# Last-round gather of expert value rows for the gathered tokens, with `v_raw` as a second spare destination in the expert stage

A Trainium2 kernel in raw Bass, reviewed for correctness before it was run.

## The reference

~~~python
import numpy as np
import jax, jax.numpy as jnp
from jax import lax
D_MODEL = 1024
BATCH = 1
SEQ = 512
DEPTH = 1
GRID_W = 64
MIX_WIDTH = D_MODEL
NA_HEADS = 8
NA_WIDTH = MIX_WIDTH // 2
NA_HEAD_DIM = NA_WIDTH // NA_HEADS
NA_WIN_ROWS = 8
NA_WIN_COLS = 16
HG_HEADS = 4
HG_WIDTH = MIX_WIDTH // 4
HG_VAL_DIM = HG_WIDTH // HG_HEADS
HG_KEY_DIM = 64
HG_KWIDTH = HG_HEADS * HG_KEY_DIM
HG_CHUNK = 64
MEM_TOKENS = 256
MEM_HEADS = 4
MEM_WIDTH = MIX_WIDTH // 4
MEM_HEAD_DIM = MEM_WIDTH // MEM_HEADS
IN_SPLITS = (NA_WIDTH, NA_WIDTH, NA_WIDTH,
             HG_KWIDTH, HG_KWIDTH, HG_KWIDTH,
             HG_WIDTH, HG_WIDTH,
             MEM_WIDTH)
IN_WIDTH = sum(IN_SPLITS)
PEER_HEADS = 8
PEER_NKEYS = 128
PEER_TOPK = 16
PEER_QDIM = 256
N_EXPERTS = PEER_NKEYS * PEER_NKEYS
PEER_BLOCK = 128
RMS_EPS = 1e-6
kernel_name = 'hybrid_natten_hgrn2_memxattn_peer_encoder'
def _rms_normalize(x):
    xf = x.astype(jnp.float32)
    return xf * lax.rsqrt(jnp.mean(xf * xf, axis=-1, keepdims=True) + RMS_EPS)
def rmsnorm(x, g):
    return (_rms_normalize(x) * g.astype(jnp.float32)).astype(x.dtype)
def neighbourhood_attention(q, k, v, rpb):
    B, T, H, Dh = q.shape
    rows = T // GRID_W
    wr = min(NA_WIN_ROWS, rows)
    wc = NA_WIN_COLS
    cols = np.arange(GRID_W)
    c0 = np.clip(cols - wc // 2, 0, GRID_W - wc)
    col_idx = c0[:, None] + np.arange(wc)[None, :]
    dc = col_idx - cols[:, None] + (NA_WIN_COLS - 1)
    bias_c = rpb[:, :, dc]
    qg = q.reshape(B, rows, GRID_W, H, Dh)
    kg = k.reshape(B, rows, GRID_W, H, Dh)
    vg = v.reshape(B, rows, GRID_W, H, Dh)
    scale = Dh ** -0.5
    def one_row(r):
        rs = jnp.clip(r - wr // 2, 0, rows - wr)
        kb = lax.dynamic_slice_in_dim(kg, rs, wr, axis=1)
        vb = lax.dynamic_slice_in_dim(vg, rs, wr, axis=1)
        kw = kb[:, :, col_idx]
        vw = vb[:, :, col_idx]
        qr = lax.dynamic_index_in_dim(qg, r, axis=1, keepdims=False)
        dr = rs + jnp.arange(wr) - r + (NA_WIN_ROWS - 1)
        bias = jnp.take(bias_c, dr, axis=1).transpose(0, 2, 1, 3)
        s = jnp.einsum('bqhd,brqjhd->bhqrj', qr, kw) * scale + bias[None].astype(qr.dtype)
        p = jax.nn.softmax(s.reshape(B, H, GRID_W, wr * wc).astype(jnp.float32), axis=-1)
        p = p.reshape(B, H, GRID_W, wr, wc).astype(v.dtype)
        return jnp.einsum('bhqrj,brqjhd->bqhd', p, vw)
    out = lax.map(one_row, jnp.arange(rows))
    return out.transpose(1, 0, 2, 3, 4).reshape(B, T, H * Dh)
def hgrn2_scan(q, k, v, log_f):
    B, T, H, K = q.shape
    V = v.shape[-1]
    n = T // HG_CHUNK
    def to_chunks(a):
        return a.reshape(B, n, HG_CHUNK, H, a.shape[-1]).transpose(1, 0, 2, 3, 4)
    causal_in_chunk = jnp.tril(jnp.ones((HG_CHUNK, HG_CHUNK), dtype=bool))[None, :, :, None, None]
    def step(S, inp):
        qc, kc, vc, lc = inp
        b = jnp.cumsum(lc, axis=1)
        o_inter = jnp.einsum('bthk,bhkv->bthv', qc * jnp.exp(b), S)
        d = b[:, :, None] - b[:, None]
        decay = jnp.exp(jnp.where(causal_in_chunk, d, -jnp.inf))
        A = jnp.einsum('bthk,bshk,btshk->bhts', qc, kc, decay)
        o = o_inter + jnp.einsum('bhts,bshv->bthv', A, vc)
        b_last = b[:, -1]
        S = jnp.exp(b_last)[..., None] * S + jnp.einsum(
            'bshk,bshv->bhkv', kc * jnp.exp(b_last[:, None] - b), vc)
        return S, o
    S0 = jnp.zeros((B, H, K, V), jnp.float32)
    _, o = lax.scan(step, S0, (to_chunks(q), to_chunks(k), to_chunks(v), to_chunks(log_f)))
    return o.transpose(1, 0, 2, 3, 4).reshape(B, T, H, V)
def hgrn2_bidirectional(q, i, f_pre_fwd, f_pre_bwd, lb_fwd, lb_bwd):
    B, T, _ = q.shape
    qh = q.astype(jnp.float32).reshape(B, T, HG_HEADS, HG_KEY_DIM)
    vh = i.astype(jnp.float32).reshape(B, T, HG_HEADS, HG_VAL_DIM)
    def gates(f_pre, lb):
        f = lb + (1.0 - lb) * jax.nn.sigmoid(f_pre.astype(jnp.float32))
        f = f.reshape(B, T, HG_HEADS, HG_KEY_DIM)
        return 1.0 - f, jnp.log(f)
    kf, lf = gates(f_pre_fwd, lb_fwd)
    kb, lbk = gates(f_pre_bwd, lb_bwd)
    o_fwd = hgrn2_scan(qh, kf, vh, lf)
    flip = lambda a: a[:, ::-1]
    o_bwd = flip(hgrn2_scan(flip(qh), flip(kb), flip(vh), flip(lbk)))
    return o_fwd + o_bwd
def memory_cross_attention(mq, mem_n, w_kv):
    B, T, _ = mq.shape
    M = mem_n.shape[1]
    kv = mem_n @ w_kv
    mk, mv = jnp.split(kv, 2, axis=-1)
    qh = mq.reshape(B, T, MEM_HEADS, MEM_HEAD_DIM)
    mk = mk.reshape(B, M, MEM_HEADS, MEM_HEAD_DIM)
    mv = mv.reshape(B, M, MEM_HEADS, MEM_HEAD_DIM)
    s = jnp.einsum('bthd,bmhd->bhtm', qh, mk) * (MEM_HEAD_DIM ** -0.5)
    p = jax.nn.softmax(s.astype(jnp.float32), axis=-1).astype(mv.dtype)
    return jnp.einsum('bhtm,bmhd->bthd', p, mv).reshape(B, T, MEM_WIDTH)
def peer_ffn(h, w_query, sub_keys, u, v):
    B, T, D = h.shape
    qp = (h @ w_query).reshape(B, T, PEER_HEADS, 2, PEER_QDIM // 2)
    s = jnp.einsum('bthcd,hcnd->bthcn', qp, sub_keys).astype(jnp.float32)
    top_s, top_i = lax.top_k(s, PEER_TOPK)
    cand_s = top_s[..., 0, :, None] + top_s[..., 1, None, :]
    cand_i = top_i[..., 0, :, None] * PEER_NKEYS + top_i[..., 1, None, :]
    cand_s = cand_s.reshape(B, T, PEER_HEADS, PEER_TOPK * PEER_TOPK)
    cand_i = cand_i.reshape(B, T, PEER_HEADS, PEER_TOPK * PEER_TOPK)
    best_s, pos = lax.top_k(cand_s, PEER_TOPK)
    eidx = jnp.take_along_axis(cand_i, pos, axis=-1)
    gate = jax.nn.softmax(best_s, axis=-1)
    nb = (B * T) // PEER_BLOCK
    E = PEER_HEADS * PEER_TOPK
    xb = h.reshape(nb, PEER_BLOCK, D)
    ib = eidx.reshape(nb, PEER_BLOCK, E)
    gb = gate.reshape(nb, PEER_BLOCK, E).astype(h.dtype)
    def block(args):
        xt, it, gt = args
        ue = u[it]
        ve = v[it]
        a = jax.nn.gelu(jnp.einsum('nd,ned->ne', xt, ue), approximate=False)
        return jnp.einsum('ne,ned->nd', a * gt, ve)
    return lax.map(block, (xb, ib, gb)).reshape(B, T, D)
def setup_inputs(seed: int = 0) -> dict:
    key = jax.random.key(seed)
    ks = jax.random.split(key, 16)
    nrm = lambda k, shape, scale: jax.random.normal(k, shape, jnp.float32) * scale
    return {
        'x': nrm(ks[0], (BATCH, SEQ, D_MODEL), 1.0),
        'mem': nrm(ks[1], (BATCH, MEM_TOKENS, D_MODEL), 1.0),
        'attn_norm_g': 1.0 + nrm(ks[2], (DEPTH, D_MODEL), 0.02),
        'w_in': nrm(ks[3], (DEPTH, D_MODEL, IN_WIDTH), D_MODEL ** -0.5),
        'na_rpb': nrm(ks[4], (DEPTH, NA_HEADS, 2 * NA_WIN_ROWS - 1, 2 * NA_WIN_COLS - 1), 0.1),
        'hg_lower_bound': nrm(ks[5], (2, DEPTH + 1, HG_KWIDTH), 0.1),
        'hg_out_norm_g': 1.0 + nrm(ks[6], (DEPTH, HG_WIDTH), 0.02),
        'mem_norm_g': 1.0 + nrm(ks[7], (DEPTH, D_MODEL), 0.02),
        'w_mem_kv': nrm(ks[8], (DEPTH, D_MODEL, 2 * MEM_WIDTH), D_MODEL ** -0.5),
        'w_out': nrm(ks[9], (DEPTH, MIX_WIDTH, D_MODEL), MIX_WIDTH ** -0.5),
        'ffn_norm_g': 1.0 + nrm(ks[10], (DEPTH, D_MODEL), 0.02),
        'peer_w_query': nrm(ks[11], (DEPTH, D_MODEL, PEER_HEADS * PEER_QDIM), D_MODEL ** -0.5),
        'peer_sub_keys': nrm(ks[12], (DEPTH, PEER_HEADS, 2, PEER_NKEYS, PEER_QDIM // 2), (PEER_QDIM // 2) ** -0.5),
        'peer_u': nrm(ks[13], (DEPTH, N_EXPERTS, D_MODEL), D_MODEL ** -0.5),
        'peer_v': nrm(ks[14], (DEPTH, N_EXPERTS, D_MODEL), 0.5),
        'final_norm_g': 1.0 + nrm(ks[15], (D_MODEL,), 0.02),
    }
def reference(x, mem, attn_norm_g, w_in, na_rpb, hg_lower_bound, hg_out_norm_g, mem_norm_g,
              w_mem_kv, w_out, ffn_norm_g, peer_w_query, peer_sub_keys, peer_u, peer_v,
              final_norm_g):
    B, T, _ = x.shape
    lb_table = jnp.cumsum(jax.nn.softmax(hg_lower_bound.astype(jnp.float32), axis=1), axis=1)
    offsets = np.cumsum(IN_SPLITS)[:-1].tolist()
    for layer in range(DEPTH):
        h = rmsnorm(x, attn_norm_g[layer])
        z = h @ w_in[layer]
        na_q, na_k, na_v, hg_q, hg_ff, hg_fb, hg_i, hg_g, mem_q = jnp.split(z, offsets, axis=-1)
        shp = (B, T, NA_HEADS, NA_HEAD_DIM)
        na_out = neighbourhood_attention(na_q.reshape(shp), na_k.reshape(shp), na_v.reshape(shp),
                                         na_rpb[layer])
        o = hgrn2_bidirectional(hg_q, hg_i, hg_ff, hg_fb, lb_table[0, layer], lb_table[1, layer])
        o = _rms_normalize(o) * hg_out_norm_g[layer].astype(jnp.float32).reshape(HG_HEADS, HG_VAL_DIM)
        hg_out = (o.reshape(B, T, HG_WIDTH) * jax.nn.silu(hg_g.astype(jnp.float32))).astype(x.dtype)
        mem_out = memory_cross_attention(mem_q, rmsnorm(mem, mem_norm_g[layer]), w_mem_kv[layer])
        mix = jnp.concatenate([na_out, hg_out, mem_out], axis=-1)
        x = x + mix @ w_out[layer]
        h2 = rmsnorm(x, ffn_norm_g[layer])
        x = x + peer_ffn(h2, peer_w_query[layer], peer_sub_keys[layer], peer_u[layer], peer_v[layer])
    return rmsnorm(x, final_norm_g)
_drawn_inputs = setup_inputs
def setup_inputs(seed=0):
    import zlib
    import numpy as np
    out = dict(_drawn_inputs(seed))
    spreads = {}
    factors = {'hg_out_norm_g': 13.135,
     'mem_norm_g': 5.814,
     'final_norm_g': 8.187,
     'na_rpb': 6.743,
     'ffn_norm_g': 3.519}
    for name, (base, spread) in spreads.items():
        noise = np.random.default_rng([zlib.crc32(name.encode()), seed]).standard_normal(out[name].shape)
        drawn = base * np.exp(spread * noise) if base else spread * noise
        out[name] = __import__('jax').numpy.asarray(drawn.astype(out[name].dtype))
    for name, factor in factors.items():
        out[name] = (out[name] * factor).astype(out[name].dtype)
    return out
~~~

## The kernel before

This version passed the check below.

Parts that the change does not touch are left out, as marked.

~~~python
from contextlib import ExitStack
import numpy as np
import concourse.bass as bass
from concourse import mybir
F32 = mybir.dt.float32
F32R = mybir.dt.float32r
U32 = mybir.dt.uint32
ALU = mybir.AluOpType
ACT = mybir.ActivationFunctionType
AX = mybir.AxisListType
P = 128
T, D, MEM = 512, 1024, 256
NT, KD, MT = T // P, D // P, MEM // P
EPS = 1e-6
GRID_W = 64
ROWS = T // GRID_W
NA_HEADS, MEM_HEADS, HG_HEADS, HD = 8, 4, 4, 64
WIN = 16
MAXK = 3 * P
RING_SLOTS = 4
FILL_FIRST = 3
SCALE = float(HD) ** -0.5
CT_NAQ, CT_NAK, CT_NAV, CT_HGQ, CT_FF, CT_FB, CT_I, CT_G, CT_MQ = 0, 4, 8, 12, 14, 16, 18, 20, 22
LEVELS = 7
CROSS_BEHIND = 5
BARE = (('lev', 2),)
HPS = 2
PH, NKEYS, TOPK = 8, 128, 16
NEG = -3.0e38
MASKED = -1.0e30
BANKS = 8
BANK = 512
EARLY_ROUTING = 64
EARLY = NKEYS
USLOTS = 4
QEVERY = 3
GATHERED = 2 * P
DENSE = T - GATHERED
CHUNK = 64
CHOSEN_BANKS = (4, 5, 0)
PLACE_BANK = 4
PICK_LAG = 4
GATES_AT = EARLY_ROUTING - 4
# ... lines 44 to 50 left out
def key_tiles(g):
    return list(range(max(0, g - 1), min(NT, g + 2)))
def mix_jobs():
    jobs = [("hT", k, 0, "dve") for k in range(KD)]
# ... lines 55 to 116 left out
NT_MASKS = 3
def mask_parts():
    return [(1, slice(0, MAXK), 0), (0, slice(P, MAXK), MAXK), (NT - 1, slice(0, 2 * P), MAXK + 2 * P)]
def build_mix(nc, dram, keep, psum):
# ... lines 121 to 124 left out
    WSLOTS = RING_SLOTS
    HALVES = 3
    RING = 3
    AHEAD = 2
    INTER_AT = 2
    MASKS_AT = 8
    keep["joint"] = ExitStack()
    keep["spare"] = keep["joint"].enter_context(nc.sbuf_tensor("spare", [P, D], F32))
    with ExitStack() as ctx:
        def sb(name, shape, dt=F32):
            return ctx.enter_context(nc.sbuf_tensor(name, shape, dt))
        def sem(name):
            return ctx.enter_context(nc.semaphore(name))
# ... lines 138 to 182 left out
        QF, KF, QB, KB = range(4)
# ... lines 184 to 208 left out
        def prepare(stage, hp, lv):
            s = level_step(hp, lv) + AHEAD
            if lv < LEVELS and s < HPS * LEVELS:
                stage(*divmod(s, LEVELS))
        def halves_of(ap, lv):
            h = 64 >> lv
            return ap.rearrange("p n (b s j) -> p n b s j", s=2, j=h)
        def mid_of(d, hp, lv):
            h = 64 >> lv
# ... lines 218 to 246 left out
        def _(sp):
# ... lines 248 to 266 left out
            for slot in range(WSLOTS - 1):
                heads = slice(done, min(NA_HEADS, (slot + 1) * KD * P // MAXK))
                done = heads.stop
                await_rest(sp, 2 * (len(z_jobs) - WSLOTS + slot) + 1)
# ... lines 271 to 404 left out
        def _(pool):
            pool.memset(arr[:, :, :, :, 0:1], 0.0).then_inc(s_scan, 1)
            def level_products(hp, lv):
# ... lines 408 to 412 left out
                for side in range(2):
                    pick = lambda ap: halves_of(ap.rearrange("p (n t) -> p n t", n=NT), lv)[:, :, :, side, :]
                    pool.tensor_tensor(pick(qk[:, s % RING, 1, :]), pick(kk[:, side, hp, :]),
                                       pick(dec[:, s % 2, 1, :]), ALU.mult).then_inc(s_qk, 1)
# ... lines 417 to 458 left out
        def _(dve):
            dve.memset(eps[:], EPS).then_inc(s_rstd, 1)
            for part, rows in enumerate((range(NT), range(NT, NT + MT))):
                c = slice(rows[0], rows[-1] + 1)
                dve.wait_ge(s_std, part + 1)
                dve.reciprocal(rstd[:, c], std[:, c]).then_inc(s_rstd, 1)
                dve.wait_ge(s_rstd, part + 2)
                for i in rows:
                    if i < NT:
                        dve.tensor_scalar(xn_of(i), xn_of(i), rstd[:, i:i + 1], None, ALU.mult).then_inc(s_xn, 1)
# ... lines 469 to 519 left out
            def decays(hp, lv):
# ... lines 521 to 523 left out
                X = [arr[:, d, hp, :, 1 - d:P + 1 - d] for d in range(2)]
# ... lines 525 to 713 left out
def build_attention(nc, dram, keep, psum):
    PAIRS_NA, PAIRS = NA_HEADS // 2, (NA_HEADS + MEM_HEADS) // 2
    UNITS = PAIRS * 2 * NT
    NA_UNITS = PAIRS_NA * 2 * NT
    S_SLOTS, T_SLOTS, T_LAG, V_LAG = 6, 4, 4, 6
    B_SLOTS = 4
    MID, EDGE = MAXK, 2 * P
    with ExitStack() as ctx:
        def sb(name, shape, dt=F32):
            return ctx.enter_context(nc.sbuf_tensor(name, shape, dt))
        def sem(name):
            return ctx.enter_context(nc.semaphore(name))
# ... lines 726 to 757 left out
        def width(u):
            return P * len(unit(u)[3])
        def rows(side):
            return slice(side * HD, side * HD + HD)
        @block.sync
# ... lines 763 to 839 left out
        def _(dve):
            dve.memset(eps[:], EPS).then_inc(s_x2, 1)
            masked_bias(dve, 0)
            def scaled_max(u):
# ... lines 844 to 846 left out
                if pair < PAIRS_NA:
# ... lines 848 to 851 left out
                    dve.tensor_tensor_reduce(prob[:, u % S_SLOTS, 0:w], psum[:, u % 4, 0:w], masked_of(h, g)[0], scale=-1.0,
                                             scalar=-NEG, op0=ALU.add, op1=ALU.min,
                                             accum_out=nmax[:, u:u + 1]).then_inc(s_max, 1)
                else:
# ... lines 856 to 883 left out
            for i in range(NT):
                for n in (2 * i, 2 * i + 1):
                    half = slice((n % 2) * BANK, (n % 2) * BANK + BANK)
                    dve.wait_ge(s_proj, n + 1)
                    dve.tensor_tensor(x_sb[:, i, half], psum[:, n % 4, :], x_sb[:, i, half], ALU.add).then_inc(s_x2, 1)
                if i:
                    h2_parts(dve, i - 1)
# ... lines 891 to 896 left out
        def _(pe):
            def scores(u):
                pair, side, g, keys = unit(u)
                w, r = width(u), rows(side)
                if u >= 4:
                    pe.wait_ge(s_max if u - 4 < NA_UNITS else s_exp, u - 3)
# ... lines 903 to 907 left out
            def turn(u):
# ... lines 909 to 913 left out
                last.then_inc(s_turned, 1)
            def values(c):
                pair, _, g, keys = unit(2 * c)
                pe.wait_ge(s_probT, 2 * c + 2)
                if c % NT == 0 and pair >= 2:
                    pe.wait_ge(s_out, pair - 1)
                for j, kt in enumerate(keys):
                    for side in range(2):
# ... lines 922 to 924 left out
                        else:
                            h = 2 * (pair - PAIRS_NA) + side
                            v = mv[:, kt, h * HD:(h + 1) * HD]
                        last = pe.matmul(psum[rows(side), 6 + pair % 2, g * P:(g + 1) * P], v,
                                         probT[:, (2 * c + side) % T_SLOTS, j * P:(j + 1) * P],
                                         start=(j == 0), stop=(j == len(keys) - 1))
                last.then_inc(s_pv, 1)
            for c in range((UNITS + V_LAG) // 2):
# ... lines 933 to 938 left out
                if 2 * c >= V_LAG:
                    values(c - V_LAG // 2)
            pe.wait_ge(s_wo, 16)
            pe.wait_ge(s_out, PAIRS)
# ... lines 943 to 951 left out
            for n in range(2 * NT):
                i, half = n // 2, slice((n % 2) * BANK, (n % 2) * BANK + BANK)
                if n >= 4:
                    pe.wait_ge(s_x2, n - 4 + 2)
                for k in range(KD):
                    src = hg_out[:, k - 4, :] if k in (4, 5) else mixT[:, k if k < 4 else k - 2, :]
                    last = pe.matmul(psum[:, n % 4, :], src[:, i * P:(i + 1) * P], w_out[:, k, half],
                                     start=(k == 0), stop=(k == KD - 1))
                last.then_inc(s_proj, 1)
# ... lines 961 to 964 left out
def build_routing(nc, dram, keep, psum):
    HC = 2 * PH
    WSLOTS, SSLOTS = 3, 4
    keep["carry"] = ExitStack()
    keep["acts"] = nc.dram_tensor("acts_first", [NKEYS, NKEYS, GATHERED], F32).ap()
    keep["u_hi2"] = keep["carry"].enter_context(nc.sbuf_tensor("u_hi2", [P, 2, KD, P], F32R))
    keep["u_lo2"] = keep["carry"].enter_context(nc.sbuf_tensor("u_lo2", [P, 2, KD, P], F32R))
    with ExitStack() as ctx:
        def sb(name, shape, dt=F32):
            return ctx.enter_context(nc.sbuf_tensor(name, shape, dt))
        def sem(name):
            return ctx.enter_context(nc.semaphore(name))
# ... lines 977 to 982 left out
        w_lo = sb("wq_lo", [P, 2, KD, P], F32R)
        keysT = sb("keysT", [P, HC, NKEYS])
        query = sb("query", [P, 2, T])
        scores = sb("scores", [P, SSLOTS, NT, NKEYS])
        top = sb("top", [P, HC, NT, TOPK])
        top_i = sb("top_i", [P, HC, NT, TOPK], U32)
# ... lines 989 to 992 left out
        HALVES = 4 * NT * TOPK
# ... lines 994 to 1125 left out
        def _(dve):
# ... lines 1127 to 1131 left out
            dve.wait_ge(s_in, 32)
            def top16(data, values, places):
                n = len(data)
                lo, hi = slice(0, 8), slice(8, 16)
                back = lambda: dve.wait_ge(s_top, steps.n - n + 1)
                for i in range(n):
                    steps.inc(dve.max(values(i)[:, lo], data[i]))
                for i in range(n):
                    back()
                    steps.inc(dve.max_index(places(i)[:, lo], values(i)[:, lo], data[i]))
                for i in range(n):
                    back()
                    steps.inc(dve.match_replace(data[i], values(i)[:, lo], data[i], NEG))
                for i in range(n):
                    back()
                    steps.inc(dve.max(values(i)[:, hi], data[i]))
                for i in range(n):
                    back()
                    steps.inc(dve.max_index(places(i)[:, hi], values(i)[:, hi], data[i]))
            def reduce_picks(h):
                dve.wait_ge(s_pick, 2 * (h + 1))
# ... lines 1153 to 1235 left out
def build_gates(nc, dram, keep, psum):
    FOUR = 4
    TILES = NKEYS - EARLY_ROUTING
    TURNS = TILES // USLOTS
    CHUNKS = DENSE // CHUNK
    QUADS = CHUNK // FOUR
    SPAN = 12
    PIECES = 8
    AHEAD = 3
    BESIDE = CHUNKS * SPAN // USLOTS
    assert USLOTS == 4 and QUADS == SPAN // 3 * 4 and CHUNKS * SPAN + PIECES < TILES
    with ExitStack() as ctx:
        def sb(name, shape, dt=F32):
            return ctx.enter_context(nc.sbuf_tensor(name, shape, dt))
        def sem(name):
            return ctx.enter_context(nc.semaphore(name))
# ... lines 1252 to 1254 left out
        keep["picked"] = nc.dram_tensor("picked", [P, 3, GATHERED], F32).ap()
        keep["later"] = ExitStack()
        keep["u_again"] = [keep["later"].enter_context(nc.semaphore(f"u_again_in{i}")) for i in range(USLOTS)]
# ... lines 1258 to 1278 left out
        def _(sp):
            def load(turn, e):
                m = turn * USLOTS + e
                wait(sp, s_ulo, m - USLOTS - AHEAD + 1)
                sp.dma_start(u_raw[:, e, :, :], dram["peer_u"][bass.ds(EARLY_ROUTING + m, 1), :, :, :]
                             .rearrange("a p k j -> p (a k) j")).then_inc(s_u[e], 16)
            def store(turn, e):
                m = turn * USLOTS + e
                sp.wait_ge(s_gel, m + 1)
                sp.dma_start(acts[bass.ds(EARLY_ROUTING + m, 1), :, :].rearrange("a j t -> j (a t)"),
                             gel[:, e % 2, 0:GATHERED]).then_inc(s_ast[e % 2], 16)
            sp.dma_start(keep["picked"], chosen[:, :, 0:GATHERED]).then_inc(s_picked, 16)
# ... lines 1291 to 1309 left out
        def _(dve):
            def one_hots(c, q):
                n, slot = c * QUADS + q, q % 4
                wait(dve, s_prod, n - 3)
                tokens = bass.ds(n * FOUR + GATHERED, FOUR)
                dve.tensor_tensor(hot_j[:, slot, :, :], iota[:].unsqueeze(1).to_broadcast([P, FOUR, P]),
                                  chosen[:, 1, tokens].unsqueeze(2).to_broadcast([P, FOUR, P]), ALU.is_equal)
                for s in range(FOUR):
                    one = bass.ds(n * FOUR + GATHERED + s, 1)
                    last = dve.tensor_scalar(hot_i[:, slot, s, :], iota[:], chosen[:, 0, one], chosen[:, 2, one],
                                             ALU.is_equal, ALU.mult)
# ... lines 1321 to 1343 left out
        def _(pe):
# ... lines 1345 to 1352 left out
            def products(c, q):
                n, slot = c * QUADS + q, q % 4
                pe.wait_ge(s_hot, n + 1)
                wait(pe, s_moved, n - 3)
# ... lines 1357 to 1372 left out
        def _(act):
# ... lines 1374 to 1383 left out
            def move(c, q):
                n, start = c * QUADS + q, q * FOUR
                if q == 0 and c >= 2:
                    act.wait_ge(s_st[c % 2], 16 * PIECES * (c // 2))
# ... lines 1388 to 1390 left out
            def store(c, piece):
                if piece == 0:
                    act.wait_ge(s_moved, (c + 1) * QUADS)
                w = P // PIECES
                rows = slice(piece * w, (piece + 1) * w)
                act.dma_start(gates[c, :, rows, :].rearrange("j i t -> j (i t)"),
                              chunk[:, c % 2, rows, :].rearrange("p i t -> p (i t)")).then_inc(s_st[c % 2], 16)
            for m in range(TILES):
                turn, e = divmod(m, USLOTS)
# ... lines 1400 to 1412 left out
def build_experts(nc, dram, keep, psum):
    E = USLOTS
    ROUNDS = NKEYS // E
    COLS = 32
    QUADS = GATHERED // 4
    PER = 2
    VG = 4 * PER
    SPOTS = 2 * (DENSE // P)
    ACTS, SUMS = SPOTS, SPOTS + 2
    CLOSE = QUADS // PER // 2
    CH = DENSE // CHUNK
    ORDER = (0, 2, 3, 1)
    assert PER * ROUNDS == QUADS and SUMS + 2 <= BANKS and E == 4
    with ExitStack() as ctx:
        def sb(name, shape, dt=F32):
            return ctx.enter_context(nc.sbuf_tensor(name, shape, dt))
        def sem(name):
            return ctx.enter_context(nc.semaphore(name))
        x_sb, gates, acts, iota = keep["x"], keep["gates"], keep["acts"], keep["iota"]
        h2hi, h2lo, u_raw, u_hi, u_lo, gel = keep["h2hi"], keep["h2lo"], keep["u_raw"], keep["u_hi"], keep["u_lo"], keep["gel"]
        v_raw = sb("v_raw", [P, E, D])
        v_hi = sb("v_hi", [P, 2, D], F32R)
        v_lo = sb("v_lo", [P, 2, D], F32R)
# ... lines 1436 to 1441 left out
        flat = sb("flat", [P, 2, GATHERED])
        row_i = sb("row_i", [P, GATHERED], U32)
        spot_i = sb("spot_i", [P, GATHERED], U32)
        spot = sb("spot", [P, GATHERED])
        coef = sb("coef", [P, 4, P // 4 * COLS])
        window = sb("window", [P, PER, 4, COLS])
        rows = sb("rows", [P, VG, D])
        fgain = sb("fgain", [P, D])
        junk = sb("junk", [P, D])
# ... lines 1451 to 1455 left out
        s_g = [sem(f"g_in{i}") for i in range(2)]
        s_rows = [sem(f"rows_in{z}") for z in range(PER + 1)]
        last_rows = u_raw[:].rearrange("p s k j -> p s (k j)")
        s_uhi, s_ulo, s_act, s_gel = sem("u5_hi_r"), sem("u5_lo_r"), sem("act5_pe"), sem("gel5_r")
        s_vhi, s_vlo, s_wgt, s_whi, s_wlo = sem("v_hi_r"), sem("v_lo_r"), sem("wgt_r"), sem("w_hi_r"), sem("w_lo_r")
        s_out, s_quad = sem("out_pe"), sem("quad_pe")
        s_picked, s_flat, s_index, s_spot, s_coef, s_window = (sem("picked_in"), sem("flat_r"), sem("index_r"),
# ... lines 1463 to 1476 left out
            body(CLOSE + 1, "open")
            with eng.Fori(CLOSE + 2, ROUNDS - 1) as it:
                body(it, "late")
            body(ROUNDS - 1, "last")
        def half_of(it, kind):
            late = kind in ("late", "last", "tail") or (isinstance(it, int) and it > CLOSE)
            return 1 if late else 0
        def tile_of(it, e, ahead):
            return it * E + e + ahead, (e + ahead) % E, it + (e + ahead) // E
        def inside(kind, e, ahead):
            return kind != "last" or e + ahead < E
        @block.sync
        def _(sp):
            def load_v(n, s):
                wait(sp, s_vlo, n - E + 1)
                sp.dma_start(v_raw[:, s, :], dram["peer_v"][bass.ds(n, 1), :, :].rearrange("a j d -> j (a d)")).then_inc(s_v[s], 16)
            def load_g(n, h):
                wait(sp, s_wgt, n - 2)
                sp.dma_start(g_in[:, h, :, :, :], gates[0:CH, :, bass.ds(n, 2), :].rearrange("c j i t -> j c i t")).then_inc(s_g[h], 16)
            def loads(it, kind):
                for e in range(E):
                    if inside(kind, e, 4):
                        n, s, _ = tile_of(it, e, 4)
                        wait(sp, s_ulo, it * E + e - 1)
                        sp.dma_start(u_raw[:, s, :, :], dram["peer_u"][bass.ds(n, 1), :, :, :]
                                     .rearrange("a p k j -> p (a k) j")).then_inc(s_u[s], 16)
                    if inside(kind, e, 3):
                        n, s, _ = tile_of(it, e, 3)
                        load_v(n, s)
                    if e % 2 == 0 and inside(kind, e, 2):
                        n, s, _ = tile_of(it, e, 2)
                        load_g(n, s // 2)
            sp.dma_start(picked[:], keep["picked"]).then_inc(s_picked, 16)
            load_v(0, 0)
            load_g(0, 0)
            load_v(1, 1)
            load_v(2, 2)
            over_rounds(sp, loads)
            sp.dma_start(fgain[:], dram["final_norm_g"].to_broadcast([P, D])).then_inc(s_fg, 16)
            for i, t in enumerate(ORDER):
                sp.wait_ge(s_fin, 2 * i + 2)
                sp.dma_start(dram["out"][t * P:(t + 1) * P, :], x_sb[:, t, :]).then_inc(s_store, 16)
            sp.wait_ge(s_store, 16 * NT)
        def token(q, j):
            return q // 32 * P + j * 32 + q % 32
        @block.gpsimd
        def _(pool):
            pool.memset(coef[:], 0.0).then_inc(s_coef, 1)
            values = dram["peer_v"].rearrange("i j d -> (i j) d")
            spots = acts.rearrange("i j (t a) -> (i j t) a", a=1)
            def gather_spots(r):
                if r:
                    pool.wait_ge(s_spot, 16 * 4 * PER * r)
                for q in range(r * PER, (r + 1) * PER):
                    for j in range(4):
                        t = token(q, j)
                        pool.indirect_dma_start(spot[:, t:t + 1], None, spots,
                                                bass.IndirectOffsetOnAxis(ap=spot_i[:, t:t + 1], axis=0)).then_inc(s_spot, 16)
            def gather_rows(r):
                if r == ROUNDS - 1:
                    pool.wait_ge(s_ulo, NKEYS - 2)
                    for j in range(4):
                        t = token(QUADS - 1, j)
                        pool.indirect_dma_start(last_rows[:, j, :], None, values,
                                                bass.IndirectOffsetOnAxis(ap=row_i[:, t:t + 1], axis=0)).then_inc(s_rows[PER], 16)
                for q in range(r * PER, min((r + 1) * PER, QUADS - 1)):
                    for j in range(4):
                        t, slot = token(q, j), (q % PER) * 4 + j
                        if q >= PER:
                            pool.wait_ge(s_quad, q - PER + 1)
                        pool.indirect_dma_start(rows[:, slot, :], None, values,
                                                bass.IndirectOffsetOnAxis(ap=row_i[:, t:t + 1], axis=0)).then_inc(s_rows[q % PER], 16)
            pool.wait_ge(s_index, 3)
            gather_spots(0)
            for r in range(ROUNDS):
                if r + 1 < ROUNDS:
                    gather_spots(r + 1)
                gather_rows(r)
        @block.scalar
        def _(act):
            def split_u(n, s, turn):
                if isinstance(turn, int) and turn == 0:
                    act.wait_ge(s_again[s], 16)
                else:
                    act.wait_ge(s_u[s], 16 * turn)
                wait(act, s_act, n - 1)
                act.copy(u_hi[:, s % 2, :, :], u_raw[:, s, :, :]).then_inc(s_uhi, 1)
            def split_v(n, s, turn):
                act.wait_ge(s_v[s], 16 * turn + 16)
                wait(act, s_out, n - 1)
                act.copy(v_hi[:, s % 2, :], v_raw[:, s, :]).then_inc(s_vhi, 1)
            def gelu(n, s):
                act.wait_ge(s_act, n + 1)
                wait(act, s_wgt, n - 1)
                act.activation(gel[:, s % 2, 0:DENSE], psum[:, ACTS + s % 2, 0:DENSE], ACT.Gelu).then_inc(s_gel, 1)
            def split_w(n, s):
                act.wait_ge(s_wgt, n + 1)
                wait(act, s_out, n - 1)
                act.copy(w_hi[:, s % 2, :], wgt[:, s % 2, :]).then_inc(s_whi, 1)
            def body(it, kind):
                for e in range(E):
                    if inside(kind, e, 2):
                        split_u(*tile_of(it, e, 2))
                    if inside(kind, e, 1):
                        n, s, turn = tile_of(it, e, 1)
                        split_v(n, s, turn)
                        gelu(n, s)
                        split_w(n, s)
            split_v(0, 0, 0)
            gelu(0, 0)
            split_w(0, 0)
            over_rounds(act, body)
            for i, t in enumerate(ORDER):
                act.wait_ge(s_acc, 2 * i + 2)
                act.activation(junk[:], x_sb[:, t, :], ACT.Square, accum_out=ss[:, i:i + 1]).then_inc(s_sq, 1)
                act.wait_ge(s_sq, i + 1)
                if i == 0:
                    act.wait_ge(s_rstd, 1)
                act.activation(std[:, i:i + 1], ss[:, i:i + 1], ACT.Sqrt, bias=eps[:, 0:1], scale=1.0 / D).then_inc(s_std, 1)
        @block.vector
        def _(dve):
            def rest_u(n, s):
                wait(dve, s_act, n - 1)
                dve.wait_ge(s_uhi, n - 1)
                dve.tensor_tensor(u_lo[:, s % 2, :, :], u_raw[:, s, :, :], u_hi[:, s % 2, :, :].bitcast(F32),
                                  ALU.subtract).then_inc(s_ulo, 1)
            def rest_v(n, s):
                dve.wait_ge(s_vhi, n + 1)
                dve.tensor_tensor(v_lo[:, s % 2, :], v_raw[:, s, :], v_hi[:, s % 2, :].bitcast(F32), ALU.subtract).then_inc(s_vlo, 1)
            def weigh(n, s, turn):
                dve.wait_ge(s_gel, n + 1)
# ... lines 1608 to 1612 left out
            def rest_w(n, s):
                dve.wait_ge(s_whi, n + 1)
                dve.tensor_tensor(w_lo[:, s % 2, :], wgt[:, s % 2, :], w_hi[:, s % 2, :].bitcast(F32), ALU.subtract).then_inc(s_wlo, 1)
            def accumulate(i, half, bank):
                dst = x_sb[:, i, half * BANK:(half + 1) * BANK]
                dve.tensor_tensor(dst, psum[:, bank, :], dst, ALU.add).then_inc(s_acc, 1)
            def coefficients(it, half):
                dve.wait_ge(s_spot, it * (16 * 4 * PER))
                c = slice(half * P, (half + 1) * P)
                two = bass.ds((it - 1 - half * CLOSE) * PER, PER)
                dve.tensor_tensor(coef[:].rearrange("p j (q c) -> p j q c", c=COLS)[:, :, two, COLS - 1],
                                  spot[:, c].rearrange("p (j q) -> p j q", j=4)[:, :, two],
                                  picked[:, 2, c].rearrange("p (j q) -> p j q", j=4)[:, :, two], ALU.mult).then_inc(s_coef, 1)
            def weights_of(it, z, half):
                q = (it - 1) * PER + z
                wait(dve, s_quad, q - PER + 1)
                dve.wait_ge(s_coef, it + 1)
                at = ((it - 1 - half * CLOSE) * PER + z) * (COLS - 1) + COLS - 1
                dve.tensor_copy(window[:, z, :, :], coef[:, :, bass.ds(at, COLS)]).then_inc(s_window, 1)
            def body(it, kind):
                for e in range(E):
# ... lines 1634 to 1636 left out
                    if kind != "first":
                        half = half_of(it, kind)
                        if e == 0:
                            coefficients(it, half)
                        if e == 1 and kind == "open" and half:
                            dve.wait_ge(s_quad, QUADS // 2)
                            for h in range(2):
                                accumulate(0, h, SUMS + h)
                        if e % 2 == 0:
                            weights_of(it, e // 2, half)
                    if inside(kind, e, 1):
                        n, s, turn = tile_of(it, e, 1)
                        rest_v(n, s)
                        weigh(n, s, turn)
                        rest_w(n, s)
            dve.memset(eps[:], EPS).then_inc(s_rstd, 1)
            dve.wait_ge(s_picked, 16)
            dve.scalar_tensor_tensor(flat[:, 0, :], picked[:, 0, :], float(NKEYS), picked[:, 1, :], ALU.mult, ALU.add).then_inc(s_flat, 1)
            dve.wait_ge(s_flat, 1)
            dve.tensor_copy(row_i[:], flat[:, 0, :]).then_inc(s_index, 1)
            for c in range(2):
                half = slice(c * P, (c + 1) * P)
                dve.scalar_tensor_tensor(flat[:, 1, half], flat[:, 0, half], float(GATHERED), iota[:], ALU.mult, ALU.add).then_inc(s_flat, 1)
            dve.wait_ge(s_flat, 3)
            dve.tensor_copy(spot_i[:, 0:P], flat[:, 1, 0:P]).then_inc(s_index, 1)
            dve.tensor_scalar(spot_i[:, P:2 * P], flat[:, 1, P:2 * P], float(P), None, ALU.add).then_inc(s_index, 1)
            rest_v(0, 0)
            weigh(0, 0, 0)
            rest_w(0, 0)
            dve.wait_ge(s_coef, 1)
            over_rounds(dve, body)
            coefficients(ROUNDS, 1)
            for z in range(PER):
                weights_of(ROUNDS, z, 1)
            dve.wait_ge(s_out, NKEYS)
            for m in range(SPOTS):
                accumulate(2 + m // 2, m % 2, m)
            dve.wait_ge(s_fg, 16)
            for i, t in enumerate(ORDER):
                if i == 1:
                    dve.wait_ge(s_quad, QUADS)
                    for half in range(2):
                        accumulate(1, half, SUMS + half)
                dve.wait_ge(s_std, i + 1)
                dve.reciprocal(rstd[:, i:i + 1], std[:, i:i + 1]).then_inc(s_rstd, 1)
                dve.wait_ge(s_rstd, i + 2)
                for half in range(2):
                    c = slice(half * BANK, (half + 1) * BANK)
                    dve.scalar_tensor_tensor(x_sb[:, t, c], x_sb[:, t, c], rstd[:, i:i + 1], fgain[:, c],
                                             ALU.mult, ALU.mult).then_inc(s_fin, 1)
        @block.tensor
        def _(pe):
            def activations(n, s):
                wait(pe, s_ulo, n - 1)
                wait(pe, s_gel, n - 1)
                for k in range(KD):
                    for a, b in ((u_hi, h2hi), (u_hi, h2lo), (u_lo, h2hi)):
                        last = pe.matmul(psum[:, ACTS + s % 2, 0:DENSE], a[:, s % 2, k, :], b[:, k, GATHERED:T],
                                         start=(k == 0 and a is u_hi and b is h2hi), stop=(k == KD - 1 and a is u_lo))
                last.then_inc(s_act, 1)
            def outputs(n, s, kind, e):
                pe.wait_ge(s_wlo, n + 1)
                pe.wait_ge(s_vlo, n + 1)
                for m in range(SPOTS):
                    t, c = slice((m // 2) * P, (m // 2 + 1) * P), slice((m % 2) * BANK, (m % 2 + 1) * BANK)
                    for a, b in ((w_hi, v_hi), (w_hi, v_lo), (w_lo, v_hi)):
                        last = pe.matmul(psum[:, m, :], a[:, s % 2, t], b[:, s % 2, c],
                                         start=(kind == "first" and e == 0 and a is w_hi and b is v_hi),
                                         stop=(kind == "last" and e == E - 1 and a is w_lo))
                last.then_inc(s_out, 1)
            def quad(it, z, kind):
                q = (it - 1) * PER + z
                pe.wait_ge(s_window, q + 1)
                if kind == "open" and z == 0 and half_of(it, kind):
                    pe.wait_ge(s_acc, 2)
                final = kind == "tail" and z == PER - 1
                pe.wait_ge(s_rows[PER if final else z], 16 * 4 if final else it * (16 * 4))
                for half in range(2):
                    c = slice(half * BANK, (half + 1) * BANK)
                    for j in range(4):
                        last = pe.matmul(psum[j * COLS:(j + 1) * COLS, SUMS + half, :], window[:, z, j, :], last_rows[:, j, c] if final else rows[:, z * 4 + j, c],
                                         start=(kind == "open" and z == 0), stop=(kind in ("close", "tail") and z == PER - 1))
                last.then_inc(s_quad, 1)
            def body(it, kind):
                for e in range(E):
                    if inside(kind, e, 1):
                        n, s, _ = tile_of(it, e, 1)
                        activations(n, s)
                    outputs(it * E + e, e, kind, e)
                if kind != "first":
                    for z in range(PER):
                        quad(it, z, kind)
            activations(0, 0)
            over_rounds(pe, body)
            for z in range(PER):
                quad(ROUNDS, z, "tail")
    keep["later"].close()
def _level_masks():
    s, t = np.arange(P)[:, None], np.arange(P)[None, :]
    out = np.zeros((P, LEVELS + 1, P), np.float32)
    for lv in range(LEVELS):
        h = 64 >> lv
        out[:, lv] = (s // (2 * h) == t // (2 * h)) & (s // h != t // h)
    out[:, LEVELS] = s == t
    return out
def _window_masks():
    out = np.full((P, NT, 3, P), MASKED, np.float32)
    q = np.arange(P)
    for g in range(NT):
        cq = g * WIN + q // ROWS
        c0 = np.clip(cq - WIN // 2, 0, GRID_W - WIN)
        for j in range(3):
            ck = (g - 1 + j) * WIN + np.arange(P) // ROWS
            inside = (ck[None, :] >= c0[:, None]) & (ck[None, :] < c0[:, None] + WIN)
            out[:, g, j][inside] = 0.0
    return out
def _pairwise_rpb(rpb):
    pad = np.pad(rpb, ((0, 0), (0, 0), (WIN, WIN))).transpose(0, 2, 1)
    return np.stack([pad[:, :, ROWS - 1 - r:2 * ROWS - 1 - r] for r in range(ROWS)]).reshape(ROWS, NA_HEADS, -1)
def _tiles(w):
    return w.reshape(KD, P, -1, P).transpose(2, 1, 0, 3)
def _columns(g):
    return g.reshape(-1, P).T
def build(nc, dram):
    gates = nc.dram_tensor("gates", [T // CHUNK, NKEYS, NKEYS, CHUNK], F32).ap()
    acts = nc.dram_tensor("acts", [EARLY, NKEYS, T], F32).ap()
    with ExitStack() as ctx:
        def sb(where, name, shape, dt=F32, side=None):
            return where.enter_context(nc.sbuf_tensor(name, shape, dt, side=side))
        psum = ctx.enter_context(nc.psum_tensor("psum", [P, BANKS, BANK], F32))
        keep = {"gates": gates, "acts": acts, "ident": sb(ctx, "ident", [P, P])}
        keep["gates_out"] = [ctx.enter_context(nc.semaphore(f"gates_out{i}")) for i in range(2)]
        with ExitStack() as mixing:
            keep["ring"] = sb(mixing, "wring", [P, RING_SLOTS * KD * P])
            keep["hg_out"] = sb(mixing, "hg_out", [P, HPS, T])
            keep["naq"] = sb(mixing, "naq", [P, 4, T])
            keep["nak"] = sb(mixing, "nak", [P, 4, T])
            keep["nav"] = sb(mixing, "nav", [P, NT, NA_HEADS * HD])
            keep["mq"] = sb(mixing, "mq", [P, 2, T])
            keep["mk"] = sb(mixing, "mk", [P, 2, MEM])
            keep["mv"] = sb(mixing, "mv", [P, MT, MEM_HEADS * HD])
            build_mix(nc, dram, keep, psum)
            keep["x"] = sb(ctx, "x_sb", [P, NT, D], side="right")
            keep["h2hi"] = sb(ctx, "h2hi", [P, KD, T], F32R, side="right")
            keep["h2lo"] = sb(ctx, "h2lo", [P, KD, T], F32R, side="right")
            keep["u_raw"] = sb(ctx, "u_raw", [P, USLOTS, KD, P], side="right")
# ... lines 1783 to 1792 left out
def kernel(x, mem, attn_norm_g, w_in, na_rpb, hg_lower_bound, hg_out_norm_g, mem_norm_g, w_mem_kv, w_out,
# ... lines 1794 to 1800 left out
    arrays = {
# ... lines 1802 to 1806 left out
        "na_rpb": _pairwise_rpb(a(na_rpb)[0]), "w_out": a(w_out)[0],
        "sub_keys": a(peer_sub_keys)[0].reshape(2 * PH, NKEYS, P).transpose(2, 0, 1),
        "peer_u": a(peer_u)[0].reshape(NKEYS, NKEYS, KD, P).transpose(0, 3, 2, 1),
        "peer_v": a(peer_v)[0].reshape(NKEYS, NKEYS, D), "final_norm_g": a(final_norm_g).reshape(1, D),
        "ident": np.eye(P, dtype=np.float32), "head_mean": head_mean, "level_masks": _level_masks(),
        "window_masks": _window_masks().reshape(P, NT, 3 * P),
# ... lines 1813 to 1816 left out
    dram = {k[3:]: nc.dram_tensor(k, v.shape, F32, kind="ExternalInput").ap() for k, v in arrays.items()}
    dram["out"] = nc.dram_tensor("out", (T, D), F32, kind="ExternalOutput").ap()
# ... lines 1819 to 1822 left out
~~~

## The change

In the last round the value rows of quad `QUADS - 2` had to wait until quad `QUADS - 4` released its slots in `rows`, which put a gather on the tail of the kernel. By then each slot of `v_raw` is free as soon as its last dense tile has been split, so the change gathers those rows into `v_raw`, slot by slot, behind `s_vlo`. The last quad still goes to `last_rows`, the spare `u_raw`. The tensor engine's tail quads take their moving operand through `row_of`, which chooses `v_raw` or `last_rows`.

~~~diff
--- before.py
+++ after.py
@@ -1538,9 +1538,15 @@
                     for j in range(4):
                         t = token(QUADS - 1, j)
                         pool.indirect_dma_start(last_rows[:, j, :], None, values,
                                                 bass.IndirectOffsetOnAxis(ap=row_i[:, t:t + 1], axis=0)).then_inc(s_rows[PER], 16)
-                for q in range(r * PER, min((r + 1) * PER, QUADS - 1)):
+                    for j in range(4):
+                        t = token(QUADS - PER, j)
+                        pool.wait_ge(s_vlo, NKEYS - E + j + 1)
+                        pool.indirect_dma_start(v_raw[:, j, :], None, values,
+                                                bass.IndirectOffsetOnAxis(ap=row_i[:, t:t + 1], axis=0)).then_inc(s_rows[0], 16)
+                    return
+                for q in range(r * PER, (r + 1) * PER):
                     for j in range(4):
                         t, slot = token(q, j), (q % PER) * 4 + j
                         if q >= PER:
                             pool.wait_ge(s_quad, q - PER + 1)
@@ -1703,8 +1709,12 @@
                         last = pe.matmul(psum[:, m, :], a[:, s % 2, t], b[:, s % 2, c],
                                          start=(kind == "first" and e == 0 and a is w_hi and b is v_hi),
                                          stop=(kind == "last" and e == E - 1 and a is w_lo))
                 last.then_inc(s_out, 1)
+            def row_of(kind, z, j):
+                if kind == "tail":
+                    return (v_raw, last_rows)[z][:, j, :]
+                return rows[:, z * 4 + j, :]
             def quad(it, z, kind):
                 q = (it - 1) * PER + z
                 pe.wait_ge(s_window, q + 1)
                 if kind == "open" and z == 0 and half_of(it, kind):
@@ -1713,9 +1723,9 @@
                 pe.wait_ge(s_rows[PER if final else z], 16 * 4 if final else it * (16 * 4))
                 for half in range(2):
                     c = slice(half * BANK, (half + 1) * BANK)
                     for j in range(4):
-                        last = pe.matmul(psum[j * COLS:(j + 1) * COLS, SUMS + half, :], window[:, z, j, :], last_rows[:, j, c] if final else rows[:, z * 4 + j, c],
+                        last = pe.matmul(psum[j * COLS:(j + 1) * COLS, SUMS + half, :], window[:, z, j, :], row_of(kind, z, j)[:, c],
                                          start=(kind == "open" and z == 0), stop=(kind in ("close", "tail") and z == PER - 1))
                 last.then_inc(s_quad, 1)
             def body(it, kind):
                 for e in range(E):
~~~

## The check

The check is the build for the chip, then a run in the instruction-level simulator with its race detector on. The run must end, and the outputs must be finite and agree with the reference within bounds. The ways it can end:

A. it passes
B. a data race: two accesses to the same memory (SBUF, PSUM or DRAM) that nothing orders, a PSUM bank conflict among them
C. a semaphore race: a wait that different increments can meet, or an increment or clear that is not ordered with a wait and can change what the wait sees
D. deadlock or hang: instructions wait on each other for ever, whether the build finds the cycle, the simulator stops, or the run times out
E. NaN or inf turns up in an output or on the way
F. wrong values: finite, but they differ from the reference by more than the check allows
G. a read of memory that was never written or still holds another tile's data, or an access out of bounds
H. the build refuses the kernel: no space, an operand or instruction that the hardware rules do not allow, or a check of the builder such as low-precision accumulation
I. the chip stops the program with an error

## The review, before the run

Constants: `NKEYS` = 128, `E` = 4, `ROUNDS` = 32, `PER` = 2, `QUADS` = 64. The change touches only pool round r = 31 and the PE's two tail quads, q = 62 and q = 63.

**Reuse of `v_raw`: safe.** The last tile in slot j is 124 + j. Its readers are ACT's `split_v` and DVE's `rest_v`, and `rest_v` waits `s_vhi, n + 1` before it raises `s_vlo`. The pool's `wait_ge(s_vlo, NKEYS - E + j + 1)` asks for 125 to 128, so both readers have finished. The sync load of that tile is ordered through `s_v`. The last `load_v` is tile 127 in slot 3, so nothing refills a slot later.

**Reuse of `u_raw` through `last_rows`: unchanged.** It waits `s_ulo >= 126`, which is tile 127, and it has its own semaphore `s_rows[PER]` with a total of 64.

**Shapes, dtypes, indices: safe.** `v_raw[:, j, :]` is [128, 1024] F32, like a `rows` slot. `row_of` gives z = 0 to `v_raw` and z = 1 to `last_rows`, matching q = 62 and q = 63. Rounds 0 to 30 cover q = 0 to 61, so dropping the `min` loses nothing.

**Deadlock: none found.** `s_vlo` up to 128 depends on `s_vhi` and on earlier DVE work. The spots for round 31 are issued before `gather_rows(30)`. No dense step waits on the new gathers.

**Totals on `s_rows[0]`: equal.** Each round adds 4 × 16 = 64. The tail waits for 32 × 64 = 2048, and all 2048 arrive.

**Order of increments on `s_rows[0]`: the doubtful place.** Before the change, the gather of q = 62 stood behind `pool.wait_ge(s_quad, q - PER + 1)`, that is `s_quad >= 61`. That means `quad(31, 0)` had finished, so the PE had already passed `s_rows[0] >= 31 * 64 = 1984`. The wait therefore also kept one round's increments apart from the next round's wait. The new branch returns before it.

What now stands before the round 31 increments is `s_ulo >= 126` and `s_vlo >= 125 + j`.
- `s_ulo = 126` comes from `rest_u(127)` in DVE's round 31. That needs `s_act >= 126`, so the PE has only done `activations(125)`, at e = 0 of its round 31.
- `s_vlo = 125` to `128` comes from `rest_v(124..127)`, which `outputs(124..127)` themselves wait for.
- `quad(31, 0)` comes after `outputs(127)` in the PE's program.

Neither wait implies that the PE has passed its wait for 1984. Neither implies that the four round 30 gathers of q = 60 into `rows` slots 0 to 3 have landed. The pool never waits on `s_rows`.

So four gathers into `rows` and up to four into `v_raw` can be in flight on one counter. The threshold 1984 can be met by, say, 48 of round 30's 64 increments plus 16 from `v_raw[:, 0, :]`. The PE would then read a `rows` slot not yet filled. The Trainium skill, "DMA: Bandwidth & Descriptors", says that DMAs in flight sharing a semaphore can satisfy a wait before the earlier one has landed, and that sharing a queue does not order completion.

The neighbouring code guards against this. `gather_spots` waits `s_spot` for all earlier rounds although its destinations never repeat. The ungated `last_rows` gather was given `s_rows[PER]`. A semaphore of its own for the `v_raw` gather, or a pool wait for `s_rows[0] >= 1984` before it, would keep the two apart.

The overlap should occur in practice: the first three `v_raw` gathers become eligible before `outputs(127)` can run. A data race on `rows` is the consequence, but the ambiguous wait is the direct report. Wrong values are less likely, because earlier gathers will often land first.

**Numerics:** same products, same accumulation order, same start and stop flags.

Least trusted: `.then_inc(s_rows[0], 16)` on the `v_raw` gathers against the PE's `it * (16 * 4)` wait at it = 31.

Chances: A 13%, B 8%, C 73%, D 2%, E 0.5%, F 1.5%, G 1%, H 0.5%, I 0.5%.
Forecast: C

## The result

The version failed with a semaphore race.

~~~text
SemaphoreRace: PE (I-15109) waits for semaphore $226 rows_in0 >= 1984, which can be met by Pool (I-12824) (incremented it to 1936), Pool (I-12828) (incremented it to 1952), Pool (I-12832) (incremented it to 1968), Pool (I-12836) (incremented it to 1984) and also by Pool (I-12869) (incremented it to 2000), Pool (I-12873) (incremented it to 2016), Pool (I-12877) (incremented it to 2032), Pool (I-12881) (incremented it to 2048): on hardware the wait may pass after either.
~~~

## The repair

A later version passed the same check. Against the failing version:

~~~diff
--- before.py
+++ after.py
@@ -1448,20 +1448,21 @@
         rows = sb("rows", [P, VG, D])
         fgain = sb("fgain", [P, D])
         junk = sb("junk", [P, D])
         ss = sb("ss4", [P, NT])
         std = sb("std4", [P, NT])
         rstd = sb("rstd4", [P, NT])
         s_u = [sem(f"u5_in{i}") for i in range(E)]
         s_v = [sem(f"v_in{i}") for i in range(E)]
         s_g = [sem(f"g_in{i}") for i in range(2)]
-        s_rows = [sem(f"rows_in{z}") for z in range(PER + 1)]
-        last_rows = u_raw[:].rearrange("p s k j -> p s (k j)")
+        s_rows = [sem(f"rows_in{z}") for z in range(PER)]
+        s_last = [sem(f"last_rows_in{z}") for z in range(PER)]
+        last_rows = [u_raw[:].rearrange("p s k j -> p s (k j)"), v_raw]
         s_uhi, s_ulo, s_act, s_gel = sem("u5_hi_r"), sem("u5_lo_r"), sem("act5_pe"), sem("gel5_r")
         s_vhi, s_vlo, s_wgt, s_whi, s_wlo = sem("v_hi_r"), sem("v_lo_r"), sem("wgt_r"), sem("w_hi_r"), sem("w_lo_r")
         s_out, s_quad = sem("out_pe"), sem("quad_pe")
         s_picked, s_flat, s_index, s_spot, s_coef, s_window = (sem("picked_in"), sem("flat_r"), sem("index_r"),
                                                                sem("spot_in"), sem("coef_r"), sem("window_r"))
         s_acc, s_fg, s_sq, s_std, s_rstd, s_fin, s_store = (sem("acc_r"), sem("fgain_in"), sem("sumsq4"), sem("std4_r"),
                                                             sem("rstd4_r"), sem("final_r"), sem("stored"))
         s_again = keep["u_again"]
         block = ctx.enter_context(nc.Block())
@@ -1528,28 +1529,27 @@
                 if r:
                     pool.wait_ge(s_spot, 16 * 4 * PER * r)
                 for q in range(r * PER, (r + 1) * PER):
                     for j in range(4):
                         t = token(q, j)
                         pool.indirect_dma_start(spot[:, t:t + 1], None, spots,
                                                 bass.IndirectOffsetOnAxis(ap=spot_i[:, t:t + 1], axis=0)).then_inc(s_spot, 16)
             def gather_rows(r):
                 if r == ROUNDS - 1:
-                    pool.wait_ge(s_ulo, NKEYS - 2)
-                    for j in range(4):
-                        t = token(QUADS - 1, j)
-                        pool.indirect_dma_start(last_rows[:, j, :], None, values,
-                                                bass.IndirectOffsetOnAxis(ap=row_i[:, t:t + 1], axis=0)).then_inc(s_rows[PER], 16)
-                    for j in range(4):
-                        t = token(QUADS - PER, j)
-                        pool.wait_ge(s_vlo, NKEYS - E + j + 1)
-                        pool.indirect_dma_start(v_raw[:, j, :], None, values,
-                                                bass.IndirectOffsetOnAxis(ap=row_i[:, t:t + 1], axis=0)).then_inc(s_rows[0], 16)
+                    for z in range(PER):
+                        for j in range(4):
+                            if z:
+                                pool.wait_ge(s_vlo, NKEYS - E + j + 1)
+                            elif j == 0:
+                                pool.wait_ge(s_ulo, NKEYS - 2)
+                            t = token(QUADS - PER + z, j)
+                            pool.indirect_dma_start(last_rows[z][:, j, :], None, values,
+                                                    bass.IndirectOffsetOnAxis(ap=row_i[:, t:t + 1], axis=0)).then_inc(s_last[z], 16)
                     return
                 for q in range(r * PER, (r + 1) * PER):
                     for j in range(4):
                         t, slot = token(q, j), (q % PER) * 4 + j
                         if q >= PER:
                             pool.wait_ge(s_quad, q - PER + 1)
                         pool.indirect_dma_start(rows[:, slot, :], None, values,
                                                 bass.IndirectOffsetOnAxis(ap=row_i[:, t:t + 1], axis=0)).then_inc(s_rows[q % PER], 16)
             pool.wait_ge(s_index, 3)
@@ -1705,28 +1705,28 @@
                 pe.wait_ge(s_vlo, n + 1)
                 for m in range(SPOTS):
                     t, c = slice((m // 2) * P, (m // 2 + 1) * P), slice((m % 2) * BANK, (m % 2 + 1) * BANK)
                     for a, b in ((w_hi, v_hi), (w_hi, v_lo), (w_lo, v_hi)):
                         last = pe.matmul(psum[:, m, :], a[:, s % 2, t], b[:, s % 2, c],
                                          start=(kind == "first" and e == 0 and a is w_hi and b is v_hi),
                                          stop=(kind == "last" and e == E - 1 and a is w_lo))
                 last.then_inc(s_out, 1)
             def row_of(kind, z, j):
-                if kind == "tail":
-                    return (v_raw, last_rows)[z][:, j, :]
-                return rows[:, z * 4 + j, :]
+                return last_rows[z][:, j, :] if kind == "tail" else rows[:, z * 4 + j, :]
             def quad(it, z, kind):
                 q = (it - 1) * PER + z
                 pe.wait_ge(s_window, q + 1)
                 if kind == "open" and z == 0 and half_of(it, kind):
                     pe.wait_ge(s_acc, 2)
-                final = kind == "tail" and z == PER - 1
-                pe.wait_ge(s_rows[PER if final else z], 16 * 4 if final else it * (16 * 4))
+                if kind == "tail":
+                    pe.wait_ge(s_last[z], 16 * 4)
+                else:
+                    pe.wait_ge(s_rows[z], it * (16 * 4))
                 for half in range(2):
                     c = slice(half * BANK, (half + 1) * BANK)
                     for j in range(4):
                         last = pe.matmul(psum[j * COLS:(j + 1) * COLS, SUMS + half, :], window[:, z, j, :], row_of(kind, z, j)[:, c],
                                          start=(kind == "open" and z == 0), stop=(kind in ("close", "tail") and z == PER - 1))
                 last.then_inc(s_quad, 1)
             def body(it, kind):
                 for e in range(E):
                     if inside(kind, e, 1):
~~~

## Which parts matter

Each of these was run through the same check:

- only the part of the repair at lines 1714 to 1716 (from `if kind == "tail":`) of the failing version: was refused by the build ("IndexError: too many indices for AP: access pattern is 2-dimensional, but 3 were indexed /   line 1693, in build_experts: @block.tensor /   line 1740, in _: quad(ROUNDS, z, "tail")")
- the repair without its part at lines 1722 to 1723 (from `final = kind == "tail" and z == PER - 1`) of the failing version: was refused by the build ("IndexError: list index out of range /   line 1800, in build: build_experts(nc, dram, keep, psum) /   line 1693, in build_experts: @block.tensor")

## Why

**The fault.** The change makes the four gathers for quad `QUADS - PER` (q = 62) end in `.then_inc(s_rows[0], 16)`. They are no longer behind `pool.wait_ge(s_quad, q - PER + 1)`. The same semaphore still counts the earlier even quads into `rows`. The PE waits for those with `pe.wait_ge(s_rows[PER if final else z], 16 * 4 if final else it * (16 * 4))`.

**The numbers in the message.** Each pool round adds 4 × 16 = 64 to `rows_in0`. Rounds 0 to 29 bring it to 1920. Round 30 gathers q = 60 into slots 0 to 3 of `rows`, giving 1936, 1952, 1968 and 1984. The `v_raw` gathers give 2000, 2016, 2032 and 2048. The refused wait, 1984 = 31 × 64, belongs to `quad(31, 0)`, which consumes q = 60. These are the two groups of four that the tool lists.

**Why nothing separates the groups.** Before the change, the gather of q = 62 waited for `s_quad >= 61`. That value means the quad for q = 60 had finished, so the PE had already passed its 1984 wait.

The new branch waits for `s_ulo >= 126` and for `s_vlo` from 125 to 128, then returns. Those values follow the splitting of the dense tiles. In the PE's last `body`, all `outputs` calls come before `quad(31, 0)`, and `outputs(127)` itself needs `s_vlo >= 128`. The pool can therefore pass every new wait while the PE has not reached 1984. The pool has no wait for the q = 60 gathers to land either. Part of the second group can thus stand in for a missing part of the first.

**What the repair does.** It declares `s_last = [sem(f"last_rows_in{z}") for z in range(PER)]`, increments `s_last[z]` in the last pool round, and makes the tail quads wait with `pe.wait_ge(s_last[z], 16 * 4)`.
- `rows_in0` now stops at 31 × 64 = 1984, so only the q = 60 gathers can complete that count.
- Each `s_last[z]` receives exactly 64, so its wait needs all four of its gathers.

This cures the ambiguity and does not merely silence the check, because no foreign increment can reach either threshold any more.

**What has nothing to do with it.** The repair also puts q = 62 into `u_raw` and q = 63 into `v_raw`, turns `last_rows` into a list, shortens `row_of` and merges the two loops. None of that changes which increments can meet the 1984 wait. Both buffers keep their release waits, `s_ulo` and `s_vlo`.

**What the runs of parts show.** Both were refused by the build. `row_of` alone indexes a `last_rows` that is not yet a list. The repair without the new wait code still indexes `s_rows[PER]`, which no longer exists. They show that the edits depend on one another. They do not isolate the semaphore from the exchange of buffers; the count above does that.

A smaller repair would keep q = 62 in `v_raw`, give its gathers one new semaphore, and let the z = 0 tail quad wait for 64 on it (not run). A pool wait for `s_rows[0] >= 1984` before those gathers is another candidate (not run). It follows the pattern of `gather_spots`, which waits for the earlier rounds' full `s_spot` count.

**Not settled.** No run shows whether the two groups overlap in time, or whether a stale row was ever read.

## On a chip

It could do harm: `quad(31, 0)` could start while a slot of `rows` still holds part of q = 58's rows, giving wrong sums with no error. This rests on the code and on the Trainium skill page "DMA: Bandwidth & Descriptors", which reports stale data on trn2 when two DMAs in flight share a semaphore. How often the timing would allow it here is not shown, and eight other gathers, four for q = 61 and four into `last_rows`, are issued between the two groups.

## The review in hindsight

The review was right in letter, wait and threshold. The deciding step was asking what the removed wait had done besides protecting the slot: "The wait therefore also kept one round's increments apart from the next round's wait." It then traced what `s_ulo` and `s_vlo` really prove and placed `quad(31, 0)` after `outputs(127)`. The tool named the same 1984 and the same two groups of four.

It also did not stop at the matching total of 2048, which would have made the counter look correct.

Two statements are loose. It calls the `last_rows` gather "ungated", though it had just said that this gather waits for `s_ulo >= 126`; it is only not gated by `s_quad`. "The overlap should occur in practice" goes further than its argument, which shows that some gathers become eligible early, not that q = 60's are still in flight then.

## What to carry to other kernels

When a DMA is moved to a new buffer and its old release wait is dropped, check what else that wait ordered: it may have kept the next round's increments away from a wait on the same semaphore. A correct final total does not help; for each intermediate threshold, list every increment that nothing orders after that wait has passed. DMAs that may be in flight together need separate semaphores when a wait is meant to count some of them and not the others, as the Trainium skill page "DMA: Bandwidth & Descriptors" advises and as the passing repair does with `s_last[z]`.
